# A change to a kernel

A Trainium2 kernel in Tile. Each change is traced through the code before it is run; then its result is given, and at the end why.

## The inputs

From the reference program:

~~~python
D_MODEL = 2048
BATCH = 1
SEQ = 256
DEPTH = 1
D_MIX = D_MODEL
ATTN_WIDTH = D_MIX // 2
SSM_WIDTH = D_MIX - ATTN_WIDTH
DIFF_HEAD_DIM = 64
N_DIFF_HEADS = ATTN_WIDTH // (2 * DIFF_HEAD_DIM)
SSM_GROUP = 16
N_SSM_GROUPS = SSM_WIDTH // SSM_GROUP
SSM_STATE = 64
D_FF = ((8 * D_MODEL) // 3 + 255) // 256 * 256
Q_BLOCK = 128
DT_MIN = 1e-3
DT_MAX = 1e-1
LN_EPS = 1e-5
RMS_EPS = 1e-5
DEEPNORM_ALPHA = (2 * DEPTH) ** 0.25
DEEPNORM_BETA = (8 * DEPTH) ** -0.25
FFN_RES_WEIGHT = 0.5
N_SUBLAYERS = 3
IN_COLS = 3 * ATTN_WIDTH + SSM_WIDTH
kernel_name = 'hymba_style_diffattn_s5_macaron_deepnorm_adaln'
~~~

The reference program's inputs, by name, type and shape:

~~~text
x: float32 [1, 256, 2048]
c: float32 [1, 2048]
w_cond: float32 [1, 2048, 18432]
b_cond: float32 [1, 18432]
ffn1_w1: float32 [1, 2048, 5632]
ffn1_w3: float32 [1, 2048, 5632]
ffn1_w2: float32 [1, 5632, 2048]
w_in: float32 [1, 2048, 4096]
lambda_q1: float32 [1, 64]
lambda_k1: float32 [1, 64]
lambda_q2: float32 [1, 64]
lambda_k2: float32 [1, 64]
subln_g: float32 [1, 128]
ssm_a_re: float32 [1, 64, 64]
ssm_a_im: float32 [1, 64, 64]
ssm_log_dt: float32 [1, 64]
ssm_b_re: float32 [1, 64, 64, 16]
ssm_b_im: float32 [1, 64, 64, 16]
ssm_c_re: float32 [1, 64, 16, 64]
ssm_c_im: float32 [1, 64, 16, 64]
ssm_d: float32 [1, 1024]
glu_w: float32 [1, 1024, 1024]
glu_b: float32 [1, 1024]
w_out: float32 [1, 2048, 2048]
ffn2_w1: float32 [1, 2048, 5632]
ffn2_w3: float32 [1, 2048, 5632]
ffn2_w2: float32 [1, 5632, 2048]
ln_g: float32 [1, 3, 2048]
ln_b: float32 [1, 3, 2048]
~~~

## The kernel

This version passes the check below. Parts that the changes do not touch are left out, as marked.

~~~python
import math
from contextlib import ExitStack
import numpy as np
import concourse.bass as bass
import concourse.tile as tile
from concourse import mybir
from concourse.masks import make_identity
F32 = mybir.dt.float32
F32R = mybir.dt.float32r
I32 = mybir.dt.int32
AF = mybir.ActivationFunctionType
ALU = mybir.AluOpType
AX = mybir.AxisListType
D = 2048
T = 256
F = 5632
NK = D // 128
NF = F // 128
ALPHA = 2.0 ** 0.25
EPS = 1e-5
LAMBDA_INIT = 0.8 - 0.6 * math.exp(0.0)
PIECES = ((0, 16), (16, 16), (32, 12))
# ... lines 23 to 35 stand in the diff
    def __init__(self, engine):
        self.engine, self.ops = engine, []
    def __getattr__(self, name):
        def call(out, *a, **k):
            n = 1
            for d in out.shape[1:]:
                n *= d
            self.ops.append((0.07 + n / 960.0, lambda: getattr(self.engine, name)(out, *a, **k)))
        return call
    def take(self):
        ops, self.ops = self.ops, []
        return ops
class Job:
    def __init__(self, mm, src, post=None):
        self.mm, self.src = mm, src
        self.pre, self.post = [], [post] if post else []
def tile_layer(tc, A, out):
    nc = tc.nc
    V, S, PE, SP, GP = nc.vector, nc.scalar, nc.tensor, nc.sync, nc.gpsimd
    with ExitStack() as ctx:
        sb = ctx.enter_context(tc.tile_pool(name="sb", bufs=1))
        ring = ctx.enter_context(tc.tile_pool(name="ring", bufs=2))
        tmp = ctx.enter_context(tc.tile_pool(name="tmp", bufs=2))
        dram = ctx.enter_context(tc.tile_pool(name="dram", bufs=1, space=bass.MemoryType.DRAM))
        psp = ctx.enter_context(tc.tile_pool(name="psp", bufs=8, space=bass.MemoryType.PSUM))
        ctx.enter_context(tc.manual_schedule())
        def psum():
            return psp.tile([128, 512], F32, tag="ps", name="ps")
        def slab(name, dt=F32):
            return sb.tile([128, D], dt, tag="slab", name=name, bufs=NSLAB)
        def small(shape, name, bufs=2, dt=F32, tag=None):
# ... lines 67 to 71 left out
        def cells(t):
            n = [0]
            def take(name=None, w=NG, dt=F32):
                n[0] += 1
                v = t[:, (n[0] - 1) * NG:(n[0] - 1) * NG + w]
                return v.bitcast(dt) if dt != F32 else v
            return take
        ident = sb.tile([128, 128], F32, tag="ident", name="ident")
        make_identity(nc, ident)
        ones = sb.tile([128, 128], F32, tag="ones", name="ones")
        V.memset(ones, 1.0)
        mask = sb.tile([128, 384], F32, tag="mask", name="mask")
        GP.memset(mask, 0.0)
        for c0 in (0, 256):
            GP.affine_select(out=mask[:, c0:c0 + 128], in_=mask[:, c0:c0 + 128], compare_op=ALU.is_ge, fill=NEG,
                             base=0, pattern=[[-1, 128]], channel_multiplier=1)
        shapes = dict(cT=(NK,), bcT=(9, NK), lngT=(3, NK), lnbT=(3, NK), s5a=(3, NG), s5d=(8,), glub=(8,), sublng=(1,))
# ... lines 89 to 96 left out
        cT, bcT, lngT, lnbT, s5a, s5d, glub, sublng = (view[k] for k in shapes)
        lamv = w1([128, 4, 64], "lamv")
        SP.dma_start(lamv, A["lamv"].rearrange("(o a) b -> o a b", o=1).to_broadcast([128, 4, 64]))
        sc = sb.tile([128, NK], F32, tag="sc", name="sc")
        S.activation(sc, cT, AF.Silu)
        modT = sb.tile([128, 9, NK], F32, tag="modT", name="modT")
        lam = sb.tile([128, 1], F32, tag="lam", name="lam")
        growD = dram.tile([2, D], F32, tag="growD", name="growD")
        scrA = dram.tile([8, 128, 1536], F32, tag="scrA", name="scrA")
        scrB = dram.tile([8, 128, D], F32, tag="scrB", name="scrB")
# ... lines 107 to 126 stand in the diff
        def gv_step(n):
            def go():
# ... lines 129 to 138 stand in the diff
                    V.scalar_tensor_tensor(out=a, in0=t, scalar=sc[:, kt:kt + 1], in1=a, op0=ALU.mult, op1=ALU.add)
                gv_load(n + GVB)
            return go
        phase = ExitStack()
        ctx.enter_context(phase)
# ... lines 144 to 185 stand in the diff
            V.tensor_scalar(k, xc, 1.4426950408889634, MAGIC, op0=ALU.mult, op1=ALU.add)
            V.tensor_scalar(k, k, MAGIC, None, op0=ALU.subtract)
            V.scalar_tensor_tensor(r, in0=k, scalar=-0.693359375, in1=xc, op0=ALU.mult, op1=ALU.add)
            V.scalar_tensor_tensor(r, in0=k, scalar=2.12194440e-4, in1=r, op0=ALU.mult, op1=ALU.add)
            V.tensor_scalar(p, r, 1.0 / 5040.0, None, op0=ALU.mult)
            for c in (720.0, 120.0, 24.0, 6.0, 2.0, 1.0):
# ... lines 192 to 194 left out
            qi = take(w=n, dt=I32)
            V.tensor_copy(qi, q)
            V.scalar_tensor_tensor(o, in0=p, scalar=1.0, in1=qi.bitcast(F32), op0=ALU.add, op1=ALU.mult)
        def vsincos(V, so, co, x, take):
            k, r, z, a, b, s, c, e = (take() for _ in range(8))
# ... lines 200 to 228 left out
        def cmul(V, ore, oim, ar, ai, br, bi, t1, t2, conj_im=False):
# ... lines 230 to 238 left out
        def s5_prep():
            E = Later(V)
            p2 = cells(st["gv"].tile([128, 38 * NG], F32, tag="cells", name="cells", bufs=1))
            are, aim, ldt = s5a[:, 0, :], s5a[:, 1, :], s5a[:, 2, :]
            dt, mag, cs, sn, lr, li, kr, ki, u, v, r4, c4, s4, q1, q2, q3, q4 = (p2() for _ in range(17))
# ... lines 244 to 248 left out
            vsincos(E, sn, cs, u, p2)
            E.tensor_tensor(lr, mag, cs, op=ALU.mult)
# ... lines 251 to 266 left out
            cmul(E, q3, q4, cs, sn, cs, sn, q1, q2)
            cmul(E, c4, s4, q3, q4, q3, q4, q1, q2)
            first = E.take()
            def wide(x, g0, g, n):
                return x[:, g0:g0 + g].unsqueeze(2).to_broadcast([128, g, n])
            def begin():
                W["a"], W["b"], W["f"] = slab("s5w"), slab("s5w"), [slab("s5f"), slab("s5f")]
# ... lines 274 to 276 left out
                GP.memset(W["b"][:, 0:1024], 0.0)
                for x in W["f"]:
                    GP.memset(x[:, 0:1280], 0.0)
                GP.dma_start(scrA[:, :, 1024:1536].rearrange("b p x -> p b x"),
                             W["b"][:, 0:512].unsqueeze(1).to_broadcast([128, 8, 512]))
                W["dI"] = W["f"][0][:, 1280:1536].rearrange("p (b x) -> p b x", b=8)
                for g in range(4):
                    sl = slice(32 * g, 32 * g + 32)
# ... lines 285 to 288 left out
            def quarter(q):
                def load():
                    GP.dma_start(W["f"][1][:, 1280:1792].rearrange("p (k x) -> p k x", k=4),
                                 A["s5bc"][:, :, q * 128:(q + 1) * 128])
                return load
            def quarter_ops(q):
                g0 = 8 * q
                def go():
                    B = [v3(W["f"][1][:, 1280:1792], i) for i in range(4)]
                    t = [v3(W["f"][0][:, 1536:1920], i) for i in range(3)]
                    w = [[v3(W["a"], 4 * r + j) for j in range(4)] for r in range(2)]
                    c = [[v3(W["a"], 8 + 4 * r + j) for j in range(4)] for r in range(2)]
                    W["c0"] = (B[2], t[2])
                    lrb, lib = wide(lr, g0, 8, 16), wide(li, g0, 8, 16)
                    cmul(E, w[0][3], w[1][3], wide(kr, g0, 8, 16), wide(ki, g0, 8, 16), B[0], B[1], t[0], t[1])
                    E.tensor_scalar(t[2], B[3], -1.0, None, op0=ALU.mult)
                    for i in range(4):
                        if i < 3:
# ... lines 307 to 313 stand in the diff
                    X = W["X"][b % 2].rearrange("p (r g j e h) -> p r g j e h", r=2, g=4, j=4, e=2)
                    Fv = W["f"][b % 2][:, 0:1280].rearrange("p (r g k e h) -> p r g k e h", r=2, g=4, k=5, e=2)
                    gs = slice(4 * (b % 2), 4 * (b % 2) + 4)
                    for e in range(2):
                        ps_ = slice(e * 64, e * 64 + 64)
                        for r in range(2):
                            src = W["a"][ps_, r * 512:(r + 1) * 512].rearrange("p (j g h) -> p g j h", j=4, h=16)
                            S.copy(X[ps_, r, :, :, e, :], src[:, gs])
                            src = W["a"][ps_, 1024 + r * 512:1024 + (r + 1) * 512].rearrange("p (j g h) -> p g j h",
                                                                                            j=4, h=16)
                            S.copy(Fv[ps_, r, :, 1:5, e, :], src[:, gs])
                            S.copy(Fv[ps_, r, :, 0, e, :], W["c0"][r][ps_, gs, :])
                return go
            def mats(b):
                def go():
                    X, Fb, est = W["X"][b % 2], W["f"][b % 2], W["est"]
                    for r in range(2):
                        p = psum()
                        for g in range(4):
                            PE.transpose(p[:, g * 128:(g + 1) * 128], X[:, (r * 4 + g) * 128:(r * 4 + g + 1) * 128],
                                         ident)
                        S.copy(est[:, r * 512:(r + 1) * 512], p)
                    GP.dma_start(scrA[b, :, 0:1024], est)
                    GP.dma_start(scrB[b, :, 0:1280], Fb[:, 0:1280])
                    pk = psum()
                    for g in range(4):
                        for r in range(2):
                            PE.matmul(pk[32 * g:32 * g + 32, 0:128],
                                      X[:, (r * 4 + g) * 128 + 96:(r * 4 + g) * 128 + 128],
                                      Fb[:, (r * 4 + g) * 160:(r * 4 + g) * 160 + 128],
                                      start=r == 0, stop=r == 1, tile_position=(0, 32 * g))
                    ks = small([128, 128], "ks", 2)
                    S.copy(ks, pk[:, 0:128])
                    GP.tensor_tensor(ks[:, 0:32], ks[:, 0:32], W["dI"][:, b, :], op=ALU.add)
                    GP.dma_start(KD[b], ks)
                    for j in range(4):
                        n = 128 - 32 * j
                        GP.dma_start(
                            scrA[b, 32 * j:32 * j + 32, 1024:1536].rearrange("p (g x) -> p g x", g=4)[:, :, 32 * j:128],
                            KD[b].rearrange("(g p) x -> p g x", g=4)[:, :, 0:n])
                return go
            def tables(hf):
                g0 = 16 * hf
                def go():
                    if hf == 0:
                        for k in ("a", "b", "f", "X", "est", "dI", "c0"):
                            W.pop(k)
                        W["cs"], W["rt"] = slab("tabc"), slab("tabr")
                    x = W["cs"].rearrange("p (r g c) -> p r g c", r=2, c=64)
# ... lines 363 to 377 left out
                            E.tensor_copy(q2, q4)
                    def store():
                        d = scrB[4 * hf:4 * hf + 4, :, 1280:2048].rearrange("b p (r x) -> p b r x", r=3)
                        for r in range(3):
                            src = W["cs"][:, r * 1024:(r + 1) * 1024] if r < 2 else W["rt"][:, 0:1024]
# ... lines 383 to 389 stand in the diff
            rest = [(1.0, begin), (0.1, quarter(0)), wait(5.0)]
            for q in range(4):
                rest += [(0.0, quarter_ops(q)), wait(1.0)]
                for b in (2 * q, 2 * q + 1):
                    rest += [(0.1, pads(b)), wait(4.0), (0.1, mats(b)), wait(1.5)]
                if q < 3:
                    rest += [(0.1, quarter(q + 1)), wait(4.0)]
            rest += [(0.0, tables(0)), (0.0, tables(1))]
            return first, rest
# ... lines 399 to 402 left out
            V.tensor_reduce(sm, pr, axis=AX.X, op=ALU.add)
            vexp(V, ex, sm, cells(w1([128, 256], "lamc")), 2)
            V.tensor_tensor(lam, ex[:, 0:1], ex[:, 1:2], op=ALU.subtract)
            V.tensor_scalar(lam, lam, LAMBDA_INIT, None, op0=ALU.add)
        class Stream:
# ... lines 408 to 424 stand in the diff
                    lo = ring.tile([128, CH], F32R, tag="lo", name="lo", bufs=AHEAD)
                    S.copy(hi, raw)
                    V.tensor_tensor(lo, raw, hi.bitcast(F32), op=ALU.subtract)
                    self.parts[self.sp] = (hi, lo)
                    self.sp += 1
                    self.load_to(self.sp + RAW)
            def run(self, n):
                for _ in range(n):
                    j = self.q[self.done]
                    for f in j.pre:
                        f()
                    j.mm(*self.parts.pop(self.done))
                    for f in j.post:
# ... lines 438 to 444 stand in the diff
        def kx(tiles, k, t0=0, t1=T):
            return tiles[k // 8][:, (k % 8) * T + t0:(k % 8) * T + t1]
        def put(hi, lo, src, scale, bias):
            f = w1([128, T], "uf")
            S.activation(f, src, AF.Identity, scale=scale, bias=bias)
            V.tensor_copy(hi, f)
            V.tensor_tensor(lo, f, hi.bitcast(F32), op=ALU.subtract)
        def form_a(p, hi, lo, UH, UL, k0, first, last):
            for k in range(8):
                w = hi[:, k * 128:(k + 1) * 128]
                PE.matmul(p, w, kx(UH, k0 + k), start=first and k == 0, stop=False)
                PE.matmul(p, w, kx(UL, k0 + k), start=False, stop=False)
            for k in range(8):
                PE.matmul(p, lo[:, k * 128:(k + 1) * 128], kx(UH, k0 + k), start=False, stop=last and k == 7)
        def form_b(pd, hi, lo, AH, AL, k0, first, last):
            for i in range(2):
                w = hi[:, i * 512:(i + 1) * 512]
                for t in range(2):
                    PE.matmul(pd[t], kx(AH, k0 + i, t * 128, t * 128 + 128), w, start=first and i == 0, stop=False)
                    PE.matmul(pd[t], kx(AL, k0 + i, t * 128, t * 128 + 128), w, start=False, stop=False)
            for i in range(2):
                for t in range(2):
                    PE.matmul(pd[t], kx(AH, k0 + i, t * 128, t * 128 + 128), lo[:, i * 512:(i + 1) * 512],
# ... lines 468 to 478 left out
        def residual(t, db, p):
            cs = slice(db * 512, (db + 1) * 512)
            Y = st["Y"][t]
            r = w2([128, 512], "r")
            V.tensor_tensor(r, p, st["G"][:, cs], op=ALU.mult)
            V.tensor_tensor(Y[:, cs], r, Y[:, cs], op=ALU.add)
            V.bn_stats(st["st"][t][:, db, :], Y[:, cs])
        def ln(sub):
            Y, sts, nxt = st["Y"], st["st"], sub + 1
            for t in range(2):
# ... lines 489 to 493 left out
                for q in range(4):
                    cs = slice(q * 512, (q + 1) * 512)
                    V.tensor_scalar(Y[t][:, cs], Y[t][:, cs], mv[:, 0:1], rs, op0=ALU.subtract, op1=ALU.mult)
            if sub < 2:
                gs, bt = small([128, NK], "gs"), small([128, NK], "bt")
                V.tensor_tensor(gs, lngT[:, sub, :], modT[:, nxt * 3 + 1, :], op=ALU.mult)
                V.tensor_tensor(bt, lnbT[:, sub, :], modT[:, nxt * 3 + 1, :], op=ALU.mult)
                V.tensor_tensor(bt, bt, modT[:, nxt * 3, :], op=ALU.add)
                st["U"] = pairs("U")
                for k2 in range(NK // 2):
                    p = psum()
                    for i in range(2):
                        for t in range(2):
                            PE.transpose(p[:, i * 256 + t * 128:i * 256 + (t + 1) * 128],
# ... lines 508 to 512 left out
            gb, bb = slab("gb"), slab("bb")
            SP.dma_start(gb, A["lng"][sub:sub + 1, :].to_broadcast([128, D]))
            SP.dma_start(bb, A["lnb"][sub:sub + 1, :].to_broadcast([128, D]))
            if sub == 2:
                for t in range(2):
                    for q in range(2):
                        cs = slice(q * 1024, (q + 1) * 1024)
                        V.tensor_tensor(Y[t][:, cs], Y[t][:, cs], gb[:, cs], op=ALU.mult)
                        V.tensor_tensor(Y[t][:, cs], Y[t][:, cs], bb[:, cs], op=ALU.add)
                        SP.dma_start(out[t * 128:(t + 1) * 128, cs], Y[t][:, cs])
                return
            X = st["X"]
            for t in range(2):
                bg.append((2.2, lambda t=t: V.tensor_tensor(X[t], Y[t], gb, op=ALU.mult)))
                bg.append((2.2, lambda t=t: V.tensor_tensor(X[t], X[t], bb, op=ALU.add)))
        def new_stats():
            st["st"] = [small([128, 4, 6], f"st{t}", 1) for t in range(2)]
        def ffn(w13, w2, nko=0):
            jobs = []
            B = {}
            def mk_ko(q, f):
                def mm(hi, lo):
                    if q == 0:
                        B["ko", f] = psum()
                    for m in range(2):
                        p = B["ko", f][:, m * 256:(m + 1) * 256]
                        for k in range(4):
                            w = hi[:, m * 512 + k * 128:m * 512 + (k + 1) * 128]
                            PE.matmul(p, w, kx(st["U"][0], 4 * q + k), start=q == 0 and k == 0 and m == 0, stop=False,
                                      skip_group_check=True)
                            PE.matmul(p, w, kx(st["U"][1], 4 * q + k), start=False, stop=False, skip_group_check=True)
                    for m in range(2):
                        p = B["ko", f][:, m * 256:(m + 1) * 256]
                        for k in range(4):
                            PE.matmul(p, lo[:, m * 512 + k * 128:m * 512 + (k + 1) * 128], kx(st["U"][0], 4 * q + k),
                                      start=False, stop=q == 3 and k == 3, skip_group_check=True)
                def post():
                    up_post(B.pop(("ko", f)), f)
                return Job(mm, w13[f, :, :, q * 512:(q + 1) * 512].rearrange("m p x -> p m x"),
                           post if q == 3 else None)
# ... lines 553 to 561 left out
            def mk_up(ft, m, h, slot):
                def mm(hi, lo):
                    if m == 0 and h == 0:
                        B["ps"] = psum()
                    form_a(B["ps"][:, m * 256:(m + 1) * 256], hi, lo, *st["U"], 8 * h, h == 0, h == 1)
                def post():
                    up_post(B["ps"], slot)
                return Job(mm, halves(w13[ft, m], h), post if m and h else None)
            def mk_down(pi, db, c, nch, f):
                def mm(hi, lo):
                    if c == 0:
                        B["pd"] = [psum(), psum()]
                    form_b(B["pd"], hi, lo, *st["H"], c * 2, c == 0, c == nch - 1)
                def post():
                    cs = slice(db * 512, (db + 1) * 512)
                    if pi == 0 and db == 0:
                        st["Y"] = [slab("Y"), slab("Y")]
                    for t in range(2):
                        p, y = B["pd"][t], st["Y"][t][:, cs]
# ... lines 581 to 586 left out
                return Job(mm, halves(w2[db, f // 4], f // 2 % 2), post if c == nch - 1 else None)
            def z(t):
                def go():
                    Y, X = st["Y"][t], st["X"][t]
                    V.tensor_tensor(Y, Y, st["G"], op=ALU.mult)
                    V.scalar_tensor_tensor(out=Y, in0=X, scalar=ALPHA, in1=Y, op0=ALU.mult, op1=ALU.add)
                return go
            for q in range(4):
                for f in range(nko):
                    jobs.append(mk_ko(q, f))
            for pi, (f0, nf) in enumerate(PIECES):
                for s in range(nko if pi == 0 else 0, nf):
                    for m in range(2):
                        for h in range(2):
                            jobs.append(mk_up(f0 + s, m, h, s))
                    if pi == 2 and s in (4, 6):
                        jobs[-1].post.append(z(s // 2 - 2))
                for db in range(4):
                    for c in range(nf // 2):
                        jobs.append(mk_down(pi, db, c, nf // 2, f0 + 2 * c))
            return jobs
        def mixer():
            jobs = []
            M = {}
            def mk_s(t, hf):
                def mm(hi, lo):
                    if hf == 0:
                        M["ps"] = psum()
                    form_a(M["ps"][:, 0:256], hi, lo, *st["U"], 8 * hf, hf == 0, hf == 1)
                def post():
                    s = w1([128, 4, 64], "sT")
                    S.copy(s, M["ps"][:, 0:256].rearrange("p (c i) -> p i c", i=4))
                    GP.dma_start(sD[t * 128:(t + 1) * 128], s)
                    if t % 4 == 3:
                        h = t // 4
                        if h == 0:
                            M["U4"] = slab("U4")
                        for i in range(4):
                            GP.dma_start(
# ... lines 626 to 628 left out
                return Job(mm, halves(A["win_a"][t], hf), post if hf else None)
            def mk_qk(h, which, hf):
                def mm(hi, lo):
                    if hf == 0:
                        M["ps"] = psum()
                    form_a(M["ps"][:, 0:256], hi, lo, *st["U"], 8 * hf, hf == 0, hf == 1)
                def post():
                    if h == 0:
                        M[which] = slab(which)
                    S.copy(M[which][:, h * T:(h + 1) * T], M["ps"][:, 0:256])
                return Job(mm, halves(A["win_a"][8 + 2 * h + (which == "k")], hf), post if hf else None)
            def mk_v(db, c):
                def mm(hi, lo):
                    if c == 0:
                        M["pd"] = [psum(), psum()]
                    form_b(M["pd"], hi, lo, *st["U"], c * 2, c == 0, c == 7)
                def post():
# ... lines 646 to 650 left out
            def s5_load(b):
                def go():
                    e, m = slab("s5e"), st["gv"].tile([128, D], F32, tag="s5m", name="s5m")
                    GP.dma_start(e[:, 0:1536], scrA[b])
                    GP.dma_start(m, scrB[b])
                    M["b", b] = (e, m)
                return go
            def s5_in(b):
                def go():
                    e, m = M["b", b]
                    cs, sn, r4 = (m[:, 1280 + 256 * i:1536 + 256 * i] for i in range(3))
                    p = psum()
                    for r in range(2):
                        for g in range(4):
                            PE.matmul(p[:, r * 256 + g * 64:r * 256 + (g + 1) * 64],
                                      e[:, r * 512 + g * 128:r * 512 + (g + 1) * 128],
                                      M["U4"][:, (4 * b + g) * 64:(4 * b + g + 1) * 64], start=True, stop=True)
                    a, c = w2([128, 2, 256], "sa"), w2([128, 2, 256], "sb")
                    bc = cs.unsqueeze(1).to_broadcast([128, 2, 256])
                    bs = sn.unsqueeze(1).to_broadcast([128, 2, 256])
                    pv = p.rearrange("p (r x) -> p r x", r=2)
                    V.tensor_tensor(a, pv, bc, op=ALU.mult)
                    V.tensor_tensor(c, pv, bs, op=ALU.mult)
                    V.tensor_tensor(a[:, 0, :], a[:, 0, :], c[:, 1, :], op=ALU.add)
                    V.tensor_tensor(a[:, 1, :], a[:, 1, :], c[:, 0, :], op=ALU.subtract)
                    for r in range(2):
                        V.tensor_tensor_scan(c[:, r, :], r4, a[:, r, :], 0.0, op0=ALU.mult, op1=ALU.add)
                    d = w2([128, 2, 256], "sd")
                    V.tensor_tensor(a, c, bc, op=ALU.mult)
                    V.tensor_tensor(d, c, bs, op=ALU.mult)
                    h = e[:, 1536:2048].rearrange("p (r g c) -> p r g c", r=2, g=4)
                    GP.memset(h[:, :, :, 0:1], 0.0)
                    V.tensor_tensor(h[:, 0, :, 1:64], a[:, 0, :].rearrange("p (g c) -> p g c", c=64)[:, :, 0:63],
                                    d[:, 1, :].rearrange("p (g c) -> p g c", c=64)[:, :, 0:63], op=ALU.subtract)
                    V.tensor_tensor(h[:, 1, :, 1:64], a[:, 1, :].rearrange("p (g c) -> p g c", c=64)[:, :, 0:63],
                                    d[:, 0, :].rearrange("p (g c) -> p g c", c=64)[:, :, 0:63], op=ALU.add)
                    M["h", b] = h
                return go
            def s5_out(b):
                def go():
                    e, m = M.pop(("b", b))
                    h = M.pop(("h", b))
                    p = psum()
                    for g in range(4):
                        o = p[:, g * 64:(g + 1) * 64]
                        PE.matmul(o, e[:, 1024 + g * 128:1024 + (g + 1) * 128], M["U4"][:, (4 * b + g) * 64:(4 * b + g + 1) * 64],
                                  start=True, stop=False)
                        for r in range(2):
                            PE.matmul(o, m[:, r * 640 + g * 160 + 32:r * 640 + (g + 1) * 160],
                                      h[:, r, g, 0:64], start=False, stop=r == 1)
                    y = w1([128, 4, 64], "y4")
                    S.copy(y, p[:, 0:256].rearrange("p (g c) -> p g c", c=64))
                    for i in range(4):
                        GP.dma_start(yD[b * 128:(b + 1) * 128, i, :].rearrange("(g p) c -> p g c", p=32),
                                     y[32 * i:32 * i + 32])
                return go
            def s5_gelu():
                yt, M["g"] = slab("yt"), slab("g")
                for t in range(8):
                    GP.dma_start(yt[:, t * T:(t + 1) * T], yD[t * 128:(t + 1) * 128].rearrange("p i c -> p (i c)"))
# ... lines 711 to 713 left out
                M["gh"], M["gl"] = [slab("gh", F32R)], [slab("gl", F32R)]
                S.copy(M["gh"][0], M["g"])
                V.tensor_tensor(M["gl"][0], M["g"], M["gh"][0].bitcast(F32), op=ALU.subtract)
            def scores(h):
                def go():
                    q, k = M["q"], M["k"]
                    mx, sm = small([128, 2, 2], "mx"), small([128, 2, 2], "sm")
                    pr = st["gv"].tile([128, 2, 384], F32, tag="pr", name="pr")
                    for c in range(2):
                        p = psum()
                        rows = slice(64 * c, 64 * c + 64)
                        PE.matmul(p[:, 0:128], q[rows, h * T:h * T + 128], k[rows, h * T:h * T + 128],
                                  start=True, stop=True)
                        PE.matmul(p[:, 128:384], q[rows, h * T + 128:h * T + 256], k[rows, h * T:(h + 1) * T],
                                  start=True, stop=True)
                        V.tensor_tensor(pr[:, c, :], p[:, 0:384], mask, op=ALU.add)
                    V.tensor_reduce(mx[:, :, 0], pr[:, :, 0:128], axis=AX.X, op=ALU.max)
                    V.tensor_reduce(mx[:, :, 1], pr[:, :, 128:384], axis=AX.X, op=ALU.max)
                    nb = small([128, 2, 2], "nb")
                    V.tensor_scalar(nb, mx, -0.125, None, op0=ALU.mult)
                    for c in range(2):
                        for t, cs in enumerate((slice(0, 128), slice(128, 384))):
                            S.activation(pr[:, c, cs], pr[:, c, cs], AF.Exp, scale=0.125, bias=nb[:, c, t:t + 1],
                                         accum_out=sm[:, c, t:t + 1])
                    ri, nl = small([128, 2, 2], "ri"), small([128, 2], "nl")
                    V.reciprocal(ri, sm)
                    V.tensor_scalar(nl, ri[:, 1, :], lam, -1.0, op0=ALU.mult, op1=ALU.mult)
                    for t, cs in enumerate((slice(0, 128), slice(128, 384))):
                        S.mul(pr[:, 1, cs], pr[:, 1, cs], nl[:, t:t + 1])
                        V.scalar_tensor_tensor(out=pr[:, 0, cs], in0=pr[:, 0, cs], scalar=ri[:, 0, t:t + 1],
                                               in1=pr[:, 1, cs], op0=ALU.mult, op1=ALU.add)
                    M["w", h] = pr
                return go
            def w_turn(h):
                def go():
                    pr = M.pop(("w", h))
                    if h % 4 == 0:
                        M["wT", h // 4] = slab("wT")
                    p = psum()
                    for i in range(3):
                        PE.transpose(p[:, i * 128:(i + 1) * 128], pr[:, 0, i * 128:(i + 1) * 128], ident)
                    S.copy(M["wT", h // 4][:, (h % 4) * 384:(h % 4 + 1) * 384], p[:, 0:384])
                return go
            def av():
                M["O"], M["ssq"] = slab("O"), small([128, 16], "ssq", 1)
                for h in range(NH):
                    w = M["wT", h // 4][:, (h % 4) * 384:(h % 4 + 1) * 384]
                    v = [M["v"][:, t * 1024 + h * 128:t * 1024 + (h + 1) * 128] for t in range(2)]
                    p = psum()
                    PE.matmul(p[:, 0:128], w[:, 0:128], v[0], start=True, stop=True)
                    PE.matmul(p[:, 128:256], w[:, 128:256], v[0], start=True, stop=False)
                    PE.matmul(p[:, 128:256], w[:, 256:384], v[1], start=False, stop=True)
# ... lines 766 to 776 left out
            def o_turn():
                M["AH"], M["AL"] = [slab("oh", F32R), slab("sh", F32R)], [slab("ol", F32R), slab("sl", F32R)]
                for h2 in range(NH // 2):
                    p = psum()
                    for i in range(4):
                        PE.transpose(p[:, i * 128:(i + 1) * 128],
# ... lines 783 to 785 left out
            def mk_glu(j):
                def mm(hi, lo):
                    M["ps"] = psum()
                    form_a(M["ps"][:, 0:256], hi, lo, M["gh"], M["gl"], 0, True, True)
                def post():
# ... lines 791 to 797 left out
                return Job(mm, halves(A["gluw"][j // 2], j % 2), post)
            def mk_o(db, c):
                def mm(hi, lo):
                    if c == 0:
                        M["pd"] = [psum(), psum()]
                    form_b(M["pd"], hi, lo, M["AH"], M["AL"], c * 2, c == 0, c == 7)
                def post():
                    for t in range(2):
                        residual(t, db, M["pd"][t])
                return Job(mm, halves(A["wout"][db, c // 2], c % 2), post if c == 7 else None)
            def z():
                st["G"] = slab("G")
                GP.dma_start(st["G"], growD[0:1, :].to_broadcast([128, D]))
                st["Y"] = [slab("Y"), slab("Y")]
# ... lines 812 to 822 left out
            for b in range(8):
                jobs[16 + 5 * b if b > 1 else 14 + b].pre.insert(0, s5_load(b))
                jobs[22 + 5 * b].pre.append(s5_in(b))
                jobs[26 + 5 * b].pre.append(s5_out(b))
            for h in range(NH):
                jobs[24 + 5 * h].pre.append(scores(h))
                jobs[28 + 5 * h if h < 7 else 64].pre.append(w_turn(h))
            jobs[64].pre += [s5_gelu, av, o_turn]
            jobs[66].pre.append(z)
            return jobs
        open_phase("ph0")
        fill, rest = s5_prep()
        fill.insert(0, (0.5, lam_prep))
        def g0_load(n):
            if n < 64 and ("g0", n) not in st:
                q, kt = divmod(n, NK)
                t = st["gv"].tile([128, 1024], F32, tag="gv", name="gv", bufs=GVB)
                SP.dma_start(t.rearrange("p (b x) -> p b x", b=2),
                             A["w_cond"][kt * 128:(kt + 1) * 128, 0:2 * D]
                             .rearrange("p (b q x) -> p b q x", b=2, q=4)[:, :, q, :])
                st["g0", n] = t
        def g0_step(n):
            q, kt = divmod(n, NK)
            for i in range(GVB):
                g0_load(n + i)
            t = st["g0", n]
            st["g0", n] = True
            on_pe = q < PEQ
# ... lines 851 to 862 stand in the diff
                              start=kt == 0 and j == 0, stop=kt == NK - 1, skip_group_check=True)
            if kt == NK - 1:
                for j in range(4 if on_pe else 8):
                    PE.matmul(p[:, j:j + 1], st["acc0", q][:, j * 128:(j + 1) * 128], ones[:, 0:1],
                              start=not on_pe and j == 0, stop=True, skip_group_check=True)
        def g0_end(q):
            ks = slice(4 * q, 4 * q + 4)
            p = st["p0", q]
            V.tensor_tensor(modT[:, 0, ks], p[:, 0:4], bcT[:, 0, ks], op=ALU.add)
            V.scalar_tensor_tensor(out=modT[:, 1, ks], in0=p[:, 4:8], scalar=1.0, in1=bcT[:, 1, ks],
                                   op0=ALU.add, op1=ALU.add)
            for k in range(4 * q, 4 * q + 4):
                put(kx(st["U"][0], k), kx(st["U"][1], k), kx(xT, k), modT[:, 1, k:k + 1], modT[:, 0, k:k + 1])
        parts = [ffn(A["f1w13"], A["f1w2"], NKO), mixer(), ffn(A["f2w13"], A["f2w2"])]
        for p in parts:
            stream.add(p)
# ... lines 879 to 885 stand in the diff
                    fill.pop(0)[1]()
        def steps(a, b):
            for n in range(a, b):
                if n < 64:
                    g0_step(n)
                    if n == 1:
                        for i in range(2):
# ... lines 893 to 935 stand in the diff
        ln(2)
def layout(inp):
    a = {k: np.asarray(v) for k, v in inp.items()}
    o = {}
    x = a["x"][0]
    o["x"] = x
    o["xT"] = x.T.reshape(NK, 128, T).transpose(1, 0, 2)
    o["cT"] = a["c"][0].reshape(NK, 128).T
    o["w_cond"] = a["w_cond"][0]
    o["bcT"] = a["b_cond"][0].reshape(9, NK, 128).transpose(2, 0, 1)
    o["bg"] = a["b_cond"][0].reshape(9, D)[2::3]
    o["lng"], o["lnb"] = a["ln_g"][0], a["ln_b"][0]
    o["lngT"] = a["ln_g"][0].reshape(3, NK, 128).transpose(2, 0, 1)
    o["lnbT"] = a["ln_b"][0].reshape(3, NK, 128).transpose(2, 0, 1)
    for i in (1, 2):
        up = [a[f"ffn{i}_w{j}"][0].reshape(NK, 128, NF, 128).transpose(2, 1, 0, 3) for j in (1, 3)]
# ... lines 952 to 961 left out
    o["win_a"] = np.concatenate([s, np.stack([q, k], 1).reshape(16, 128, NK, 128)]).reshape(24, 128, D)
# ... lines 963 to 976 left out
    o["cst"] = np.concatenate([o.pop(k).reshape(128, -1) for k in ("cT", "bcT", "lngT", "lnbT", "s5a", "s5d", "glub",
# ... lines 978 to 991 left out
~~~

## The check

Each version is built for the chip and then run in the instruction-level simulator with its race detector on. The run must end, and the outputs must be finite and agree with the reference within bounds. A version can fail by a data race, a semaphore race, a deadlock, NaN or inf, wrong values, a read of memory that it has not written, or a refusal by the build. The simulator fills memory that was never written with NaN and refuses most reads of bytes that still belong to an earlier tile. Tile gives a tile its slot at its first write; tiles of one tag take their slots in the order in which the code first writes them, while other ready work may be reordered; a deadlock over slots is found when the kernel is built. The race detector takes semaphore waits and drains, with what follows from them, as order. Queue order serves between TensorE's matmuls and transposes, except in the row-tile case below; on another engine it does not order a compute instruction's write after an earlier compute instruction's read, whatever the distance. It also counts as data races, when nothing orders them, two engines on one PSUM bank and 32-partition quadrant, reads included; two matmuls from different row tiles of one tiling mode into one bank and quadrant; and two Pool instructions in which different Q7 cores both read or both write the same 16 partitions, the cores being counted from each operand's start partition. A wait on an engine's compute instruction covers its earlier compute instructions. Most reads of SBUF or PSUM bytes last written under another tensor's name are refused, padding included.

## Change 1, to the kernel above

~~~diff
--- before.py
+++ after.py
@@ -23,13 +23,13 @@
 NH = 8
 NG = 32
 NSLAB = 14
-GVB = 4
+GVB = 3
 CH = 1024
-RAW = 6
+RAW = 5
 AHEAD = 4
 NKO = 6
 PEQ = 0
-R_F1 = 2.5
+R_F1 = (0.9, 1.0)
 MAGIC = 12582912.0
 NEG = -1.0e30
 class Later:
@@ -107,20 +107,23 @@
         KD = dram.tile([8, 128, 128], F32, tag="KD", name="KD")
         sD = dram.tile([1024, 4, 64], F32, tag="sD", name="sD")
         yD = dram.tile([1024, 4, 64], F32, tag="yD", name="yD")
-        st = {"rate": 1.0, "credit": 0.0}
+        st = {"rate": (0.0, 0.0)}
         gv_tiles, gv_order = {}, []
-        bg = []
-        def drain(budget=None):
-            st["credit"] = 1e9 if budget is None else min(st["credit"], budget) + budget
-            while bg and st["credit"] > 0.0:
-                cost, f = bg.pop(0)
-                f()
-                st["credit"] -= cost
-            if budget is None:
-                st["credit"] = 0.0
+        bg, bg5 = [], []
+        credit = {0: 0.0, 1: 0.0}
+        def drain(*budgets):
+            for i, q in enumerate((bg, bg5)):
+                b = budgets[i] if budgets else 1e9
+                credit[i] = min(credit[i], b) + b
+                while q and credit[i] > 0.0:
+                    cost, f = q.pop(0)
+                    f()
+                    credit[i] -= cost
+                if not budgets:
+                    credit[i] = 0.0
         def gv_load(n):
             if n < len(gv_order) and n not in gv_tiles:
-                blk, kt, h = gv_order[n]
+                blk, h, kt = gv_order[n]
                 t = st["gv"].tile([128, 1024], F32, tag="gv", name="gv", bufs=GVB)
                 SP.dma_start(t, A["w_cond"][kt * 128:(kt + 1) * 128, blk * D + h * 1024:blk * D + (h + 1) * 1024])
                 gv_tiles[n] = t
@@ -129,10 +132,10 @@
                 for i in range(GVB):
                     gv_load(n + i)
                 t = gv_tiles.pop(n)
-                blk, kt, h = gv_order[n]
-                if kt == 0 and h == 0:
-                    st["acc"] = slab("acc")
-                a = st["acc"][:, h * 1024:(h + 1) * 1024]
+                blk, h, kt = gv_order[n]
+                if kt == 0:
+                    st["acc", blk, h] = st["gv"].tile([128, 1024], F32, tag="acc", name="acc")
+                a = st["acc", blk, h]
                 if kt == 0:
                     V.tensor_scalar(a, t, sc[:, 0:1], None, op0=ALU.mult)
                 else:
@@ -144,42 +147,49 @@
         def open_phase(name):
             phase.close()
             st["gv"] = phase.enter_context(tc.tile_pool(name=name, bufs=2))
-        def mod_cols(blk, p):
-            V.tensor_tensor(modT[:, blk, :], p[:, 0:NK], bcT[:, blk, :], op=ALU.add)
-            if blk % 3 == 1:
-                V.tensor_scalar(modT[:, blk, :], modT[:, blk, :], 1.0, None, op0=ALU.add)
-        def gv_cols(blk):
+        def gv_sum(blk, h):
             def go():
-                p = psum()
-                for j in range(NK):
-                    PE.matmul(p[:, j:j + 1], st["acc"][:, j * 128:(j + 1) * 128], ones[:, 0:1], start=True, stop=True)
-                mod_cols(blk, p)
-            return go
-        def gv_rows(blk):
-            sub = blk // 3
-            w = 1.0 if sub == 1 else 0.5
-            def go():
-                g = slab("G")
-                for q in range(4):
+                a = st.pop(("acc", blk, h))
+                if blk % 3 < 2:
+                    p = psum()
+                    ks = slice(8 * h, 8 * h + 8)
+                    for j in range(8):
+                        PE.matmul(p[:, j:j + 1], a[:, j * 128:(j + 1) * 128], ones[:, 0:1], start=True, stop=True)
+                    V.tensor_tensor(modT[:, blk, ks], p[:, 0:8], bcT[:, blk, ks], op=ALU.add)
+                    if blk % 3 == 1:
+                        V.tensor_scalar(modT[:, blk, ks], modT[:, blk, ks], 1.0, None, op0=ALU.add)
+                    return
+                sub = blk // 3
+                if h == 0:
+                    st["g"] = slab("G")
+                g = st["g"]
+                for q in range(2 * h, 2 * h + 2):
                     p = psum()
                     cs = slice(q * 512, (q + 1) * 512)
-                    PE.matmul(p, ones, st["acc"][:, cs], start=True, stop=False)
+                    PE.matmul(p, ones, a[:, (q % 2) * 512:(q % 2 + 1) * 512], start=True, stop=False)
                     brow = w2([1, 512], "brow")
                     SP.dma_start(brow, A["bg"][sub:sub + 1, cs])
                     PE.matmul(p, ones[0:1, :], brow, start=False, stop=True)
-                    V.tensor_scalar(g[:, cs], p, 1.0, w, op0=ALU.add, op1=ALU.mult)
-                if sub == 1:
-                    GP.dma_start(growD[0:1, :], g[0:1, :])
-                else:
-                    st["G"] = g
+                    V.tensor_scalar(g[:, cs], p, 1.0, 1.0 if sub == 1 else 0.5, op0=ALU.add, op1=ALU.mult)
+                if h == 1:
+                    st.pop("g")
+                    if sub == 1:
+                        GP.dma_start(growD[0:1, :], g[0:1, :])
+                    else:
+                        st["G"] = g
             return go
-        def add_block(blk):
-            for kt in range(NK):
+        def add_block(*blks):
+            late = None
+            for blk in blks:
                 for h in range(2):
-                    gv_order.append((blk, kt, h))
-                    bg.append((1.2, gv_step(len(gv_order) - 1)))
-            bg.append((4.0, lambda: None))
-            bg.append((0.5, gv_rows(blk) if blk % 3 == 2 else gv_cols(blk)))
+                    for kt in range(NK):
+                        gv_order.append((blk, h, kt))
+                        bg.append((1.2, gv_step(len(gv_order) - 1)))
+                        if kt == 3 and late:
+                            bg.append((0.3, late))
+                    late = gv_sum(blk, h)
+            bg.append((3.0, lambda: None))
+            bg.append((0.3, late))
         def vexp(V, o, x, take, n=NG):
             xc, k, r, p, q = (take(w=n) for _ in range(5))
             V.tensor_scalar(xc, x, 89.0, -104.0, op0=ALU.min, op1=ALU.max)
@@ -307,7 +317,7 @@
                             cmul(E, w[0][2 - i], w[1][2 - i], w[0][3 - i], w[1][3 - i], lrb, lib, t[0], t[1])
                         src = (B[2], t[2]) if i == 0 else (c[0][i - 1], c[1][i - 1])
                         cmul(E, c[0][i], c[1][i], src[0], src[1], lrb, lib, t[0], t[1], True)
-                    bg[0:0] = E.take()
+                    bg5[0:0] = E.take()
                 return go
             def pads(b):
                 def go():
@@ -383,7 +393,7 @@
                             GP.dma_start(d[:, :, r, :], src.rearrange("p (b x) -> p b x", b=4))
                         if hf == 1:
                             W.clear()
-                    bg[0:0] = E.take() + [(0.1, store)]
+                    bg5[0:0] = E.take() + [(0.1, store)]
                 return go
             def wait(n=2.5):
                 return (n, lambda: None)
@@ -408,17 +418,18 @@
             def __init__(self):
                 self.jobs, self.q, self.raws, self.parts = [], [], {}, {}
                 self.ld = self.sp = self.done = 0
+                self.limit = 10 ** 6
             def add(self, jobs):
                 self.q += jobs
             def load_to(self, k):
-                while self.ld < min(k, len(self.q)):
+                while self.ld < min(k, len(self.q), self.limit):
                     t = ring.tile([128, CH], F32, tag="raw", name="raw", bufs=RAW)
                     src = self.q[self.ld].src
                     SP.dma_start(t if len(src.shape) == 2 else t.rearrange("p (a b) -> p a b", a=src.shape[1]), src)
                     self.raws[self.ld] = t
                     self.ld += 1
             def split_to(self, k):
-                while self.sp < min(k, len(self.q)):
+                while self.sp < min(k, len(self.q), self.limit):
                     self.load_to(self.sp + 1)
                     raw = self.raws.pop(self.sp)
                     hi = ring.tile([128, CH], F32R, tag="hi", name="hi", bufs=AHEAD)
@@ -438,7 +449,7 @@
                         f()
                     self.done += 1
                     self.split_to(self.done + AHEAD)
-                    drain(st["rate"])
+                    drain(*st["rate"])
         stream = Stream()
         def pairs(name):
             return [slab(name + "h", F32R) for _ in range(2)], [slab(name + "l", F32R) for _ in range(2)]
@@ -851,12 +862,15 @@
             w = 512 if on_pe else 1024
             if kt == 0:
                 st["acc0", q] = w2([128, 512], "acc0") if on_pe else slab("acc0")
-                st["p0", q] = psum()
+                if on_pe:
+                    st["p0", q] = psum()
                 V.tensor_scalar(st["acc0", q][:, 0:w], t[:, 0:w], sc[:, 0:1], None, op0=ALU.mult)
             else:
                 V.scalar_tensor_tensor(out=st["acc0", q][:, 0:w], in0=t[:, 0:w], scalar=sc[:, kt:kt + 1],
                                        in1=st["acc0", q][:, 0:w], op0=ALU.mult, op1=ALU.add)
-            p = st["p0", q]
+            if not on_pe and kt == NK - 1:
+                st["p0", q] = psum()
+            p = st.get(("p0", q))
             if on_pe:
                 for j in range(4):
                     PE.matmul(p[:, 4 + j:5 + j], t[:, 512 + j * 128:640 + j * 128], sc[:, kt:kt + 1],
@@ -879,7 +893,7 @@
         new_stats()
         st["U"] = pairs("U")
         xT = [slab("xT"), slab("xT")]
-        st["rate"] = 0.0
+        st["rate"] = (0.0, 0.0)
         def fill1():
             for _ in range(2):
                 if fill:
@@ -893,43 +907,46 @@
                             SP.dma_start(xT[i].rearrange("p (k t) -> p k t", t=T), A["xT"][:, 8 * i:8 * i + 8, :])
                     if n > 1:
                         fill1()
+                    if (n + GVB) % NK == NK - 1:
+                        stream.limit = NKO * ((n + GVB) // NK + 1)
+                        if stream.limit > 3 * NKO:
+                            stream.limit = 10 ** 6
+                        stream.load_to(stream.sp + RAW)
         nj = NKO
+        stream.limit = 0
         steps(0, 18)
-        stream.load_to(RAW)
         for q in range(4):
             g0_end(q)
-            if q == 0:
-                stream.split_to(AHEAD)
+            stream.split_to(stream.done + AHEAD)
             for i in range(nj):
                 a, b = 18 + 16 * q + (16 * i) // nj, 18 + 16 * q + (16 * i + 16) // nj
                 stream.q[stream.done].post.append(lambda a=a, b=b: steps(a, b))
                 stream.run(1)
         while fill:
             fill1()
-        bg.extend(fill)
-        bg.extend(rest)
-        for b in (2, 4, 3, 5, 7):
-            add_block(b)
+        bg5.extend(fill)
+        bg5.extend(rest)
+        add_block(4, 3, 7, 2, 5)
         def load_x():
             st["X"] = [slab("X"), slab("X")]
             for t in range(2):
                 SP.dma_start(st["X"][t], A["x"][t * 128:(t + 1) * 128, :])
-        stream.q[140].post.append(load_x)
-        st["rate"] = R_F1 / 2
+        stream.q[185].post.append(load_x)
+        st["rate"] = R_F1
         stream.run(len(parts[0]) - 4 * nj)
         drain()
         open_phase("ph1")
         ln(0)
-        st["rate"] = 1.5
+        st["rate"] = (1.5, 0.0)
         stream.run(64)
         open_phase("ph2")
         add_block(6)
-        st["rate"] = 1.25
+        st["rate"] = (1.25, 0.0)
         stream.run(40)
         drain()
         ln(1)
         add_block(8)
-        st["rate"] = 0.3
+        st["rate"] = (0.3, 0.0)
         new_stats()
         stream.run(len(parts[2]))
         drain()
~~~

### Trace

1. Hunks in order.
 - Constants: `GVB` 4→3 and `RAW` 6→5 (tags `gv` and `raw`); `R_F1` becomes a pair.
 - `drain` serves two queues, `bg` and `bg5`, each with its own credit.
 - `gv_order` entries become `(blk, h, kt)`. The accumulator leaves the slab tag for a `[128,1024]` tile `acc` in the phase pool, `bufs=2`.
 - `gv_sum(blk, h)` replaces `gv_cols`, `gv_rows` and `mod_cols`, using banks of `ps`, `modT`, slab `G`, `brow` and `growD`.
 - `add_block(*blks)` delays each sum to `kt == 3` of the next half.
 - S5 work goes to `bg5`.
 - `Stream` gains `limit`. `p0` is taken at the last `kt`.
 - The main program changes block order, rates, the `load_x` position (140→185) and the staged limits.

2. Space. Before, phase 0 held 4×4096 for `gv` plus 38×32×4 = 4864 for cells, so 21248 bytes. Phase 1 held `s5m` 16384 plus `pr` 2×3072, so 22528. Now phase 0 holds 12288 + 4864 + 8192 = 25344. Phase 2 holds 12288 + 8192 = 20480. The peak of the phase pools rises by 2816 while `raw` falls by 4096. The total shrinks by 1280 bytes.

3. Can three `acc` tiles be live? Half 0 of block 4 writes `acc` at kt=0 to 15. Half 1 takes the second slot at its kt=0. After kt=3 the `late` for half 0 pops and reads the first. The first half of block 3 starts 12 steps later, with the first slot's last reader already emitted. A middle trip, (7,1) to (2,0), is identical. At the end, `bg.append((0.3, late))` consumes (5,1). Two slots are enough.

4. `gv` with three slots. `gv_step(n)` loads n, n+1, n+2, computes on n, then loads n+3 into n's slot after its reader. `g0_step(n)` loads n+2 at most, and that slot belonged to n-1, already consumed. At the end of a list `n < len(gv_order)` stops the prefetch, so a later `add_block(6)` loads its own tiles in the new pool. No wait points forward in the program.

5. `raw` with five slots. `split_to` pops index sp, reads it with `S.copy` and `V.tensor_tensor`, increments sp and loads up to sp+5. Outstanding indices are sp to sp+4, which is five. The call added in `steps` uses the same bound.

6. Could `limit` starve a job, so that `self.parts.pop(self.done)` finds no key?
 - `steps(0,18)` reaches n=12, where 15 % 16 == 15 gives limit 6. `split_to(4)` then works.
 - In q=0, job 4 runs steps 28 to 30 and n=28 raises the limit to 12. Before that, parts 0 to 5 exist. After job 5, `split_to(10)` is allowed.
 - In q=1, n=44 falls in job 10 and gives 18, while parts up to 11 exist.
 - In q=2, n=60 falls in job 16 and gives 24 > 18, so the limit opens. Parts up to 17 exist.
 Every pop finds its key.

7. `p0`. With `PEQ = 0`, `on_pe` is false, so the bank is first needed at kt=15. `if not on_pe and kt == NK - 1:` takes it just before the eight column matmuls. The first has start true and clears the bits; the rest find them clear and overwrite, as the PSUM page of the Trainium skill states. Six `ko` banks plus one `p0` make seven of eight. `st.get` returning None earlier is used only under `on_pe`.

8. `gv_sum` operands. For column blocks, `a[:, j*128:...]` for j=0..7 gives columns 8h..8h+7, and `ks` matches. Each column is one closed group. For row blocks, q=2h and 2h+1 read `a` at 0 and 512, and `g[:, cs]` uses the global q. The two matmuls accumulate in one bank with start first. The weight is 1.0 for sub 1 and 0.5 otherwise, as before. Vector reads one PSUM input per instruction. `growD` receives all 2048 values only at h=1.

9. Is `st["G"]` ready for `z`? Piece 0 spans jobs 24 to 95, piece 1 96 to 191, piece 2 starts at 192; `z(0)` is a post of job 211. The sum for (2,1) has 132 steps and seven earlier sums before it: 158.4 + 2.1 = 160.5. At 0.9 per job it runs at drain 179, job 202. That precedes 211. `X` is loaded at job 185, also before it. Block 5 writes only `st["g"]`, so it does not replace `st["G"]`. Its sum ends near job 243, inside the 264 jobs.

10. Slab pressure, limit 14. At job 71 `Y` joins U 4, H 4 and the four named S5 slabs, making 14. The definitions of `X` and `est` are in omitted lines. The old order also ran S5 first, past job 71, so this point keeps the same mix less `acc`. G of block 2 begins at cost 139.2 + 1.8 = 141, drain 157, job 180. `X` at 185 adds two. U 4, H 4, Y 2, G 1, X 2 is 13, so `tabc` and `tabr` must be finished by then.

11. How long is `bg5`? Fixed entries: 6.1 + 4×1.0 + 8×5.7 + 3×4.1 = 68. A quarter has 8 `cmul` calls; at six operations of 128 elements each that is about 10, so 40 in all. The omitted body of `cmul` leaves that an estimate. The tables double 16 groups to 64 columns, roughly 15 per half. The total is near 138, so `store` is emitted near job 162 at rate 1.0. The slack to 185 is about 23 units. At job 224 the second `G` makes 4+4+2+2+2 = 14, still within the tag.

12. Does interleaving the queues disturb the S5 chain? `bg5[0:0] = E.take()` still puts the vector work ahead of `pads`, and `W` is touched by `bg5` only. The two queues share only banks of `ps` and the engines, and each bank is taken and evacuated inside one closure. `drain()` empties both before `open_phase("ph1")`.

13. Consumers of `modT`: `ln(0)` uses blocks 3 and 4, complete at the drain. `ln(1)` uses 6 and 7; block 6 costs about 42 against 40×1.25 plus a drain. Block 8 costs about 42 at 0.3, finishing near job 140 of the third part, before `z` at 187. `w_turn(7)` reads the phase 1 tile `pr` in job 64's pre, after `open_phase("ph2")`. The first phase 2 `gv` and `acc` writes come in a later drain, so the read is emitted first. Tile's release depends on all accessors.

14. Weighing. No certain fault was found. The riskiest new access is the slab pair `X` at job 185 beside `G` and the tables; it rests on the `bg5` total of step 11, partly in omitted lines. The new accumulator slots are closed by `if kt == 3 and late:`, and `G` before `z` by job 202 against 211. The forecast is a pass, with a slot deadlock as the main remaining risk.

Verdict before the run: it passes the check (chance of passing: 77 in 100).

### Result

The version passed the check.

## Why change 1 passed

A near version deadlocked:

~~~text
DeadlockException: Deadlock detected!
Tile Y_3031 (needed by I-3033, InstTensorCopy from kernel.py::593) is waiting for a slot of tag 'slab' of pool 'sb' (bufs=14); all of that tag's slots are held by G_2334, Hh_1143, Hh_1144, Hl_1145, Hl_1146, Uh_108, Uh_109, Ul_110, Ul_111, Y_3030, s5f_1382, s5f_1383, s5w_1380, s5w_1381.
Tile raw_3038 (needed by I-3039, InstDMACopy from kernel.py::428) is waiting for a slot of tag 'raw' (without tag= or offset=, a tile's tag is its name) of pool 'ring' (bufs=5); all of that tag's slots are held by raw_2929, raw_2951, raw_2969, raw_2990, raw_3011.
[cut]
~~~

From that version to this one:

~~~diff
--- before.py
+++ after.py
@@ -30,5 +30,5 @@
 NKO = 6
 PEQ = 0
-R_F1 = (0.9, 0.7)
+R_F1 = (0.9, 1.0)
 MAGIC = 12582912.0
 NEG = -1.0e30
@@ -927,10 +927,10 @@
         bg5.extend(fill)
         bg5.extend(rest)
-        add_block(2, 4, 3, 5, 7)
+        add_block(4, 3, 7, 2, 5)
         def load_x():
             st["X"] = [slab("X"), slab("X")]
             for t in range(2):
                 SP.dma_start(st["X"][t], A["x"][t * 128:(t + 1) * 128, :])
-        stream.q[140].post.append(load_x)
+        stream.q[185].post.append(load_x)
         st["rate"] = R_F1
         stream.run(len(parts[0]) - 4 * nj)
~~~

The code decides it: tag `slab` has `NSLAB = 14` slots. The first down projection closes at job 71 and writes both `Y` slabs. With four `U`, four `H` and the two `s5w` and two `s5f` slabs, that makes 14, with none spare. Any `G` written before the S5 slabs are released would be a fifteenth.

The line that keeps it right is `add_block(4, 3, 7, 2, 5)`. Block 2 is the first that writes `G`, and it comes after 116 steps and six sums: 139.2 + 1.8 = 141, at 0.9 per job about job 180. The near version had `add_block(2, 4, 3, 5, 7)`. Its `G` comes after 20 steps, 24.0, about job 50. Its message lists exactly that set: `G_2334`, four `H`, four `U`, `Y_3030`, two `s5f`, two `s5w`, with `Y_3031` waiting. The `raw` wait printed beside it is likely a consequence.

When job 71's post runs, 47 drains have passed, so only about 47 units of S5 could have run even at 1.0, less than its 68 of fixed entries, so the order of the blocks, not the faster S5 rate, clears this point. The rate and the move of `load_x` from 140 to 185 guard the later crowding by `tabc`, `tabr` and `X`. No run of either alone is shown.

On a chip. No chip run of this version is shown, and a pass in the simulator leaves that open.

The trace in hindsight. The forecast was right. Step 10 decided it: 14 slabs at job 71 and `G` only near 180. The message confirms its S5 count of four.

False words:
- Step 10, "the same mix less `acc`": the old code queued S5 ahead of the blocks, so no `acc` was held then either.
- Step 12, "share only banks of `ps` and the engines": both also take `slab` slots, the very fault of the near version.
- Step 13, "before `z` at 187": it is 211. "finishing near job 140" omits four entries of 2.2: 50.8 / 0.3 gives about 170.

Step 14 ranked `X` at 185 as the riskiest access; the near version failed earlier, where `G` meets `Y`. Step 11 rested on omitted `cmul` and table lines; the pass settles that doubt for the build.

To carry over. When background work is reordered or split into queues that share a slot tag, list the live tiles of that tag at each foreground allocation, and place the first write of every background tile by its accumulated cost.
